# Completion waits on the Pool engine across the sample phase: padding memsets, query placement, gating and the low-part subtract

A Trainium2 kernel in raw Bass, reviewed for correctness before it was run.

## The reference

~~~python
import math
import jax, jax.numpy as jnp
from jax import lax
import numpy as np
D_MODEL = 1024
BATCH = 1
SEQ = 1024
DEPTH = 1
DEC_BATCH = 8
DEC_SEQ = 16
PAST_LEN = 1024
CHUNK = 64
HEAD_DIM = 64
WINDOW = 128
WIN_CHUNKS = WINDOW // CHUNK
WIN_ROWS = WIN_CHUNKS * CHUNK
BAND = (WIN_CHUNKS + 1) * CHUNK
A_HEADS = 8
A_KV_HEADS = 2
A_GROUP = A_HEADS // A_KV_HEADS
A_WIDTH = A_HEADS * HEAD_DIM
A_KV_COLS = A_KV_HEADS * HEAD_DIM
B_HEADS = 4
B_V_DIM = 2 * HEAD_DIM
B_WIDTH = B_HEADS * B_V_DIM
B_QK_COLS = B_HEADS * 2 * HEAD_DIM
MIX_WIDTH = A_WIDTH + B_WIDTH
PLE_DIM = 256
Q_BLOCK = 128
NORM_EPS = 1e-6
SUBLN_EPS = 1e-5
NEG_INF = -1e30
IN_SIZES = (A_WIDTH, A_KV_COLS, A_KV_COLS, A_WIDTH, B_QK_COLS, B_QK_COLS, B_WIDTH, B_WIDTH)
IN_COLS = sum(IN_SIZES)
SPLIT_AT = tuple(int(c) for c in np.cumsum(IN_SIZES)[:-1])
kernel_name = 'hymba_swa_sink_diffattn_alibi_streaming_step'
def rms_norm(x, g, eps=NORM_EPS):
    x32 = x.astype(jnp.float32)
    y = x32 * lax.rsqrt(jnp.mean(x32 * x32, axis=-1, keepdims=True) + eps)
    return y.astype(x.dtype) * g
def alibi_slopes(n):
    return jnp.exp2(-8.0 * jnp.arange(1, n + 1, dtype=jnp.float32) / n)
def lambda_init(layer):
    return 0.8 - 0.6 * math.exp(-0.3 * layer)
def split_in(h, w_in):
    B, S = h.shape[:2]
    qa, ka, va, za, qb, kb, vb, zb = jnp.split(h @ w_in, SPLIT_AT, axis=-1)
    return (qa.reshape(B, S, A_KV_HEADS, A_GROUP, HEAD_DIM),
            ka.reshape(B, S, A_KV_HEADS, HEAD_DIM),
            va.reshape(B, S, A_KV_HEADS, HEAD_DIM),
            za,
            qb.reshape(B, S, B_HEADS, 2, HEAD_DIM),
            kb.reshape(B, S, B_HEADS, 2, HEAD_DIM),
            vb.reshape(B, S, B_HEADS, B_V_DIM),
            zb)
def sink_softmax(logits, sink):
    m = jnp.maximum(jnp.max(logits, axis=-1, keepdims=True), sink)
    e = jnp.exp(logits - m)
    return e / (jnp.sum(e, axis=-1, keepdims=True) + jnp.exp(sink - m))
def window_attn_prompt(q, k, v, sinks):
    B, S = q.shape[:2]
    NC = S // CHUNK
    qc = q.reshape(B, NC, CHUNK, A_KV_HEADS, A_GROUP, HEAD_DIM)
    pad = ((0, 0), (WIN_CHUNKS, 0), (0, 0), (0, 0), (0, 0))
    kp = jnp.pad(k.reshape(B, NC, CHUNK, A_KV_HEADS, HEAD_DIM), pad)
    vp = jnp.pad(v.reshape(B, NC, CHUNK, A_KV_HEADS, HEAD_DIM), pad)
    kb = jnp.concatenate([kp[:, j:j + NC] for j in range(WIN_CHUNKS + 1)], axis=2)
    vb = jnp.concatenate([vp[:, j:j + NC] for j in range(WIN_CHUNKS + 1)], axis=2)
    s = jnp.einsum('bnikgd,bnjkd->bnkgij', qc, kb,
                   preferred_element_type=jnp.float32) * (HEAD_DIM ** -0.5)
    qi = jnp.arange(CHUNK)
    kj = jnp.arange(BAND)
    dist = jnp.abs(qi[:, None] + WIN_ROWS - kj[None, :]).astype(jnp.float32)
    bias = -alibi_slopes(A_HEADS).reshape(A_KV_HEADS, A_GROUP, 1, 1) * dist
    valid = (jnp.arange(NC)[:, None] * CHUNK - WIN_ROWS + kj[None, :]) >= 0
    s = jnp.where(valid[:, None, None, None, :], s + bias, NEG_INF)
    p = sink_softmax(s, sinks.astype(jnp.float32).reshape(A_KV_HEADS, A_GROUP, 1, 1))
    o = jnp.einsum('bnkgij,bnjkd->bnikgd', p.astype(v.dtype), vb)
    return o.reshape(B, S, A_WIDTH)
def window_attn_sample(q, k, v, ck, cv, sinks):
    Bd, T = q.shape[:2]
    kk = jnp.concatenate([ck, k], axis=1)
    vv = jnp.concatenate([cv, v], axis=1)
    s = jnp.einsum('bikgd,bjkd->bkgij', q, kk,
                   preferred_element_type=jnp.float32) * (HEAD_DIM ** -0.5)
    dist = jnp.abs(jnp.arange(T)[:, None] + WIN_ROWS
                   - jnp.arange(WIN_ROWS + T)[None, :]).astype(jnp.float32)
    s = s - alibi_slopes(A_HEADS).reshape(A_KV_HEADS, A_GROUP, 1, 1) * dist
    p = sink_softmax(s, sinks.astype(jnp.float32).reshape(A_KV_HEADS, A_GROUP, 1, 1))
    o = jnp.einsum('bkgij,bjkd->bikgd', p.astype(v.dtype), vv)
    return o.reshape(Bd, T, A_WIDTH), kk[:, -WIN_ROWS:], vv[:, -WIN_ROWS:]
def diff_lambda(lq1, lk1, lq2, lk2, layer):
    f = jnp.float32
    return (jnp.exp(jnp.sum(lq1.astype(f) * lk1.astype(f)))
            - jnp.exp(jnp.sum(lq2.astype(f) * lk2.astype(f))) + lambda_init(layer))
def diff_weighted_values(q, k, v, qpos, kpos, valid, lam):
    s = jnp.einsum('bihmd,bjhmd->bhmij', q, k,
                   preferred_element_type=jnp.float32) * (HEAD_DIM ** -0.5)
    dist = jnp.abs(qpos[:, None] - kpos[None, :]).astype(jnp.float32)
    s = s - alibi_slopes(B_HEADS)[:, None, None, None] * dist
    if valid is not None:
        s = jnp.where(valid, s, NEG_INF)
    p = jax.nn.softmax(s, axis=-1)
    a = p[:, :, 0] - lam * p[:, :, 1]
    return jnp.einsum('bhij,bjhe->bihe', a.astype(v.dtype), v)
def diff_attn_prompt(q, k, v, lam):
    B, S = q.shape[:2]
    NQB = S // Q_BLOCK
    qb = q.reshape(B, NQB, Q_BLOCK, B_HEADS, 2, HEAD_DIM).transpose(1, 0, 2, 3, 4, 5)
    kpos = jnp.arange(S)
    def block(args):
        qblk, n = args
        qpos = n * Q_BLOCK + jnp.arange(Q_BLOCK)
        valid = (kpos[None, :] // CHUNK) <= (qpos[:, None] // CHUNK)
        return diff_weighted_values(qblk, k, v, qpos, kpos, valid, lam)
    o = lax.map(block, (qb, jnp.arange(NQB)))
    return o.transpose(1, 0, 2, 3, 4).reshape(B, S, B_HEADS, B_V_DIM)
def diff_attn_sample(q, k, v, ck, cv, lam):
    Bd, T = q.shape[:2]
    P = ck.shape[1]
    kk = jnp.concatenate([ck.reshape(Bd, P, B_HEADS, 2, HEAD_DIM), k], axis=1)
    vv = jnp.concatenate([cv, v], axis=1)
    qpos = P + jnp.arange(T)
    kpos = jnp.arange(P + T)
    return diff_weighted_values(q, kk, vv, qpos, kpos, None, lam)
def diff_out(o, subln_g, layer):
    B, S = o.shape[:2]
    o = rms_norm(o, subln_g, SUBLN_EPS) * (1.0 - lambda_init(layer))
    return o.reshape(B, S, B_WIDTH)
def merge(oa, za, ob, zb, w_out):
    return jnp.concatenate([oa * jax.nn.silu(za), ob * jax.nn.silu(zb)], axis=-1) @ w_out
def finish(x, mix, p, post_g, w_gate, w_ple, ple_g):
    h = x + rms_norm(mix, post_g)
    return h + jax.nn.sigmoid(h @ w_gate) * rms_norm(p @ w_ple, ple_g)
def setup_inputs(seed: int = 0) -> dict:
    key = jax.random.key(seed)
    ks = jax.random.split(key, 24)
    f = jnp.float32
    n = lambda k, shape, s=1.0: (jax.random.normal(k, shape, f) * s).astype(f)
    return {
        'x_prompt': n(ks[0], (BATCH, SEQ, D_MODEL)),
        'x_sample': n(ks[1], (DEC_BATCH, DEC_SEQ, D_MODEL)),
        'cache_a_k': n(ks[2], (DEPTH, DEC_BATCH, WIN_ROWS, A_KV_HEADS, HEAD_DIM)),
        'cache_a_v': n(ks[3], (DEPTH, DEC_BATCH, WIN_ROWS, A_KV_HEADS, HEAD_DIM)),
        'cache_b_k': n(ks[4], (DEPTH, DEC_BATCH, PAST_LEN, B_HEADS, 2 * HEAD_DIM)),
        'cache_b_v': n(ks[5], (DEPTH, DEC_BATCH, PAST_LEN, B_HEADS, B_V_DIM)),
        'p_prompt': n(ks[6], (DEPTH, BATCH, SEQ, PLE_DIM)),
        'p_sample': n(ks[7], (DEPTH, DEC_BATCH, DEC_SEQ, PLE_DIM)),
        'pre_norm_g': 1.0 + n(ks[8], (DEPTH, D_MODEL), 0.05),
        'post_norm_g': 1.0 + n(ks[9], (DEPTH, D_MODEL), 0.05),
        'w_in': n(ks[10], (DEPTH, D_MODEL, IN_COLS), D_MODEL ** -0.5),
        'a_sinks': n(ks[11], (DEPTH, A_HEADS), 0.5),
        'b_lambda_q1': n(ks[12], (DEPTH, HEAD_DIM), 0.1),
        'b_lambda_k1': n(ks[13], (DEPTH, HEAD_DIM), 0.1),
        'b_lambda_q2': n(ks[14], (DEPTH, HEAD_DIM), 0.1),
        'b_lambda_k2': n(ks[15], (DEPTH, HEAD_DIM), 0.1),
        'b_subln_g': 1.0 + n(ks[16], (DEPTH, B_V_DIM), 0.05),
        'w_out': n(ks[17], (DEPTH, MIX_WIDTH, D_MODEL), MIX_WIDTH ** -0.5),
        'w_gate': n(ks[18], (DEPTH, D_MODEL, D_MODEL), D_MODEL ** -0.5),
        'w_ple': n(ks[19], (DEPTH, PLE_DIM, D_MODEL), PLE_DIM ** -0.5),
        'ple_norm_g': 1.0 + n(ks[20], (DEPTH, D_MODEL), 0.05),
    }
def reference(x_prompt, x_sample, cache_a_k, cache_a_v, cache_b_k, cache_b_v,
              p_prompt, p_sample, pre_norm_g, post_norm_g, w_in, a_sinks,
              b_lambda_q1, b_lambda_k1, b_lambda_q2, b_lambda_k2, b_subln_g,
              w_out, w_gate, w_ple, ple_norm_g):
    xp, xs = x_prompt, x_sample
    akp, avp, bkp, bvp = [], [], [], []
    aks, avs, bks, bvs = [], [], [], []
    for l in range(DEPTH):
        lam = diff_lambda(b_lambda_q1[l], b_lambda_k1[l], b_lambda_q2[l], b_lambda_k2[l], l)
        B, S = xp.shape[:2]
        qa, ka, va, za, qb, kb, vb, zb = split_in(rms_norm(xp, pre_norm_g[l]), w_in[l])
        oa = window_attn_prompt(qa, ka, va, a_sinks[l])
        ob = diff_out(diff_attn_prompt(qb, kb, vb, lam), b_subln_g[l], l)
        mix = merge(oa, za, ob, zb, w_out[l])
        xp = finish(xp, mix, p_prompt[l], post_norm_g[l], w_gate[l], w_ple[l], ple_norm_g[l])
        akp.append(ka[:, S - WIN_ROWS:])
        avp.append(va[:, S - WIN_ROWS:])
        bkp.append(kb.reshape(B, S, B_HEADS, 2 * HEAD_DIM))
        bvp.append(vb)
        Bd, T = xs.shape[:2]
        qa, ka, va, za, qb, kb, vb, zb = split_in(rms_norm(xs, pre_norm_g[l]), w_in[l])
        oa, nak, nav = window_attn_sample(qa, ka, va, cache_a_k[l], cache_a_v[l], a_sinks[l])
        ob = diff_out(diff_attn_sample(qb, kb, vb, cache_b_k[l], cache_b_v[l], lam), b_subln_g[l], l)
        mix = merge(oa, za, ob, zb, w_out[l])
        xs = finish(xs, mix, p_sample[l], post_norm_g[l], w_gate[l], w_ple[l], ple_norm_g[l])
        aks.append(nak)
        avs.append(nav)
        bks.append(kb.reshape(Bd, T, B_HEADS, 2 * HEAD_DIM))
        bvs.append(vb)
    return (xp, xs,
            jnp.stack(akp), jnp.stack(avp), jnp.stack(bkp), jnp.stack(bvp),
            jnp.stack(aks), jnp.stack(avs), jnp.stack(bks), jnp.stack(bvs))
_drawn_inputs = setup_inputs
def setup_inputs(seed=0):
    import zlib
    import numpy as np
    out = dict(_drawn_inputs(seed))
    spreads = {}
    factors = {'a_sinks': 5.123, 'b_lambda_q2': 8.0, 'ple_norm_g': 3.191}
    for name, (base, spread) in spreads.items():
        noise = np.random.default_rng([zlib.crc32(name.encode()), seed]).standard_normal(out[name].shape)
        drawn = base * np.exp(spread * noise) if base else spread * noise
        out[name] = __import__('jax').numpy.asarray(drawn.astype(out[name].dtype))
    for name, factor in factors.items():
        out[name] = (out[name] * factor).astype(out[name].dtype)
    return out
~~~

## The kernel before

This version failed with a data race:

~~~text
RaceCondition: Serialization hazard (Pool instruction with Q7 core 4 writing SBUF partitions 64-79 then Pool instruction with Q7 core 0 writing SBUF partitions 64-79): the earlier instruction is Pool instruction #164 and engine Pool is only synchronized with Pool instructions through #162 when the current instruction issues; two Q7 cores both reading, or both writing, the same 16 SBUF partitions at the same time can corrupt data and hang the Pool engine (seen on trn2 hardware). Make the Pool engine wait for the earlier instruction's completion before it issues the current one.
Earlier instruction:
I-4849 :  PL Memset out=[dt.float32@smp_prob1_set+1040:[[1280, 128], [1, 96]]] mode=Const constant=0  update:S[smp_padded]++1
Current instruction:
I-4853 :  PL TensorCopy out=[dt.float32@sample_q_slot_b0_set+8208:[[128, 64], [32, 4], [1, 16]]] in=[dt.float32@qo_set+595488:[[9216, 64], [1152, 4], [1, 16]]]  update:S[sample_q_ready]++1
~~~

Parts that the change does not touch are left out, as marked.

~~~python
from contextlib import ExitStack
import numpy as np
import concourse.bass as bass
from concourse import mybir
F32 = mybir.dt.float32
F32R = mybir.dt.float32r
ALU = mybir.AluOpType
ACT = mybir.ActivationFunctionType
AX_X = mybir.AxisListType.X
P = 128
D = 1024
KT = D // P
SEQ = 1024
NT = SEQ // P
DEC = 8
DSEQ = 16
TOK = SEQ + DEC * DSEQ
TT = TOK // P
NCH = 3
RUN = TOK // NCH
PAST = 1024
CHUNK = 64
NCHUNK = SEQ // CHUNK
BAND = 3 * CHUNK
WIN = 2 * CHUNK
HD = 64
AG = 4
BH = 4
PLE = 256
PKT = PLE // P
ROWS = 5 * P
LAMBDA_INIT = 0.2
EPS = 1e-6
SUB_EPS = 1e-5
MASKED = -1e30
HIGHEST = 3e38
SCALE = HD ** -0.5
NZ = 8
NKV = 5
NQ = 8
NB_IN = NZ + 2 * NKV + NQ
G_KV = NZ // 2
G_Q = G_KV + NKV
G_IN = NB_IN // 2
# ... lines 45 to 47 left out
def pipeline(eng, lags, pieces, period):
# ... lines 49 to 60 left out
    for last, steps in pieces:
        start = min(first - (-(most + 2) // period), last)
        if last - start == 1:
            start = last
# ... lines 65 to 76 left out
def encoder_step(nc, xT, pT, w_in, w_out, w_gate, w_ple, gains, lam_in, sinks, tables,
                 kb_cache, vb_cache, ka_cache, va_cache, yT, kT_out, vT_out, rolled_k, rolled_v):
    z_dram = nc.dram_tensor("z_scratch", [NZ, P, TOK], F32, kind="Internal").ap()
    vnew_dram = nc.dram_tensor("v_new_scratch", [DEC * DSEQ, ROWS], F32, kind="Internal").ap()
    with ExitStack() as whole:
        qo = whole.enter_context(nc.sbuf_tensor("qo", [P, 8, TOK], F32))
        consts = whole.enter_context(nc.sbuf_tensor("consts", [P, 2 * P], F32))
        ident = consts[:, 0:P]
        ones = consts[:, P:2 * P]
        gain = whole.enter_context(nc.sbuf_tensor("gain", [P, gains.shape[1]], F32))
        g_pre, g_post, g_ple, g_sub = gain[:, 0:8], gain[:, 8:16], gain[:, 16:24], gain[:, 24:25]
        w_slot = [whole.enter_context(nc.sbuf_tensor(name, [P, KT, P], dtype))
                  for name, dtype in (("w_raw", F32), ("w_hi", F32R), ("w_lo", F32R))]
        with ExitStack() as attention:
            kT = attention.enter_context(nc.sbuf_tensor("kT", [P, 5, TOK], F32))
            v_tok = attention.enter_context(nc.sbuf_tensor("v_tok", [P, TT, ROWS], F32))
# ... lines 93 to 95 left out
            arena = attention.enter_context(nc.sbuf_tensor("arena", [P, 2 * BH * PAST], F32))
            ahead = Ahead(nc, attention, kT, v_tok, arena, diff_q.neg_lam, sinks, tables, kb_cache, vb_cache, ka_cache, va_cache, vnew_dram)
            window_q, sample_q = WindowQ(nc, attention, qo), SampleQ(nc, attention, qo)
            with ExitStack() as prompt:
                diff_o = prompt.enter_context(nc.sbuf_tensor("diff_o", [P, BH * NT, P], F32))
# ... lines 101 to 104 left out
class Maker:
    def __init__(self, nc, ctx, phase):
        self.nc, self.ctx, self.phase = nc, ctx, phase
    def sb(self, name, shape, dtype=F32):
        return self.ctx.enter_context(self.nc.sbuf_tensor(f"{self.phase}_{name}", shape, dtype))
    def ps(self, name, shape):
        return self.ctx.enter_context(self.nc.psum_tensor(f"{self.phase}_{name}", shape, F32))
    def sem(self, name):
        return self.ctx.enter_context(self.nc.semaphore(f"{self.phase}_{name}"))
class Rsqrt:
    STEPS = 5
# ... lines 116 to 476 left out
class SampleQ:
# ... lines 478 to 486 left out
    PLACES = 4
# ... lines 488 to 495 left out
def diff_prompt(nc, ahead, diff_q, window_q, o, arena, qo, kT, v_tok, ident):
    with ExitStack() as ctx:
        mk = Maker(nc, ctx, "diff")
        slot, q_ready = diff_q.slot, diff_q.ready
        prob = [arena[:, 2 * SEQ * p:2 * SEQ * (p + 1)].rearrange("p (m k) -> p m k", m=2) for p in range(4)]
        turned = [mk.sb(f"turned{p}", [P, NT, P]) for p in range(2)]
# ... lines 502 to 516 left out
        PER_HEAD = banks_before[NT]
        def banks(t):
            return [(b, min(4, t + 1 - 4 * b)) for b in range(1 + (t >= 4))]
        block = ctx.enter_context(nc.Block())
        @block.sync
# ... lines 522 to 524 left out
        def _(pool):
# ... lines 526 to 530 left out
            stages(pool, BH, NT, [(0, place)])
            pool.wait_ge(q_ready, 2 * BH * NT)
            window_q.zero(pool)
            ahead.zero_own(pool)
# ... lines 535 to 539 left out
        def _(pe):
            def scores(h, t):
                for m in range(2):
                    pe.wait_ge(q_ready, 2 * (8 * h + t) + m + 1)
                    wait(pe, biased, 2 * (8 * h + t) + m - 1)
                    for c in range(0, (t + 1) * P, 512):
                        n = min(512, (t + 1) * P - c)
                        last = pe.matmul(score[m][:, c:c + n], slot[t % 2][m][:], kT[:, h + 1, c:c + n],
                                         start=True, stop=True)
# ... lines 549 to 569 left out
        def _(dve):
            dve.wait_ge(diff_q.strip_in, 16)
            def bias(h, t):
# ... lines 573 to 582 left out
                for m in range(2):
# ... lines 584 to 586 left out
                    dve.tensor_tensor_reduce(prob[t % 4][:, m, 0:n], score[m][:, 0:n], strip[:, SEQ - n:SEQ],
                                             1.0, HIGHEST, ALU.add, ALU.min,
                                             nmax[t % 2][:, m:m + 1]).then_inc(biased, 1)
            def weigh(h, t):
# ... lines 591 to 627 left out
def window_prompt(nc, ahead, window_q, sample_q, diff_o, qo, kT, v_tok, ident, g_sub):
    NORM = NCHUNK // 4
    with ExitStack() as ctx:
# ... lines 631 to 654 left out
        d_turn = mk.ps("d_turn", [P, 512])
        padded, nsink_done, scored = mk.sem("padded"), mk.sem("nsink_done"), mk.sem("scored")
        biased, max_ready, over_done = mk.sem("biased"), mk.sem("max_ready"), mk.sem("over_done")
        exp_done, den_done, inv_done = mk.sem("exp_done"), mk.sem("den_done"), mk.sem("inv_done")
# ... lines 659 to 674 left out
        def _(pool):
            for p in range(2):
                pool.memset(prob[p][:, :, (1 - p) * BAND:(1 - p) * BAND + CHUNK], 0.0).then_inc(padded, 1)
            pool.wait_ge(padded, 2)
            def place(g, r):
                if isinstance(g, int) and g == 0:
# ... lines 681 to 703 left out
                first = 1 if isinstance(g, int) and g == 0 else 0
                for b in range(first, 2):
                    wait(pe, (out_act, out_dve)[b], item)
                    for h in range(AG):
                        last = pe.transpose(blocks[:, b, h * P:(h + 1) * P],
                                            prob[r][:, h, b * P:(b + 1) * P], ident)
                last.then_inc(block_ready, 1)
            def average(g, r):
                item = 2 * g + r
                pe.wait_ge(out_act, item + 1)
                pe.wait_ge(out_dve, item + 1)
                wait(pe, o_done, item)
                first = 1 if isinstance(g, int) and g == 0 else 0
                for h in range(AG):
                    for b in range(first, 2):
                        last = pe.matmul(mixed[:, h * P:(h + 1) * P], turned[r][:, b, h * P:(h + 1) * P],
                                         v_tok[:, g - 1 + b, 0:P], start=(b == first), stop=(b == 1))
                last.then_inc(av_done, 1)
            def turn_o(g, r):
                item = 2 * g + r
                pe.wait_ge(o_done, item + 1)
                wait(pe, o_out, 2 * item)
                for h in range(AG):
                    last = pe.transpose(o_turn[:, h * P:(h + 1) * P], o[r][:, h, :], ident)
                last.then_inc(o_turned, 1)
            def turn_diff(g, r):
                j = 2 * (g - NORM) + r
                pe.wait_ge(d_scaled, j + 1)
                wait(pe, d_out, j)
                for i in range(4):
                    last = pe.transpose(d_turn[:, i * P:(i + 1) * P], normed[:, i, :], ident)
                last.then_inc(d_turned, 1)
            pipeline(pe, (0, 1, 2, 3, 2), [(NORM, (scores, turn, average, turn_o, None)),
                                           (2 * NORM, (scores, turn, average, turn_o, turn_diff))], 2)
        @block.vector
        def _(dve):
            dve.wait_ge(ahead.band_in, 32)
            dve.wait_ge(padded, 2)
            dve.tensor_scalar(nsink[:], ahead.sink[:, 0:AG], -1.0, None, ALU.mult).then_inc(nsink_done, 1)
            dve.wait_ge(nsink_done, 1)
            dve.tensor_scalar(gain_sub[:], g_sub, 1.0 - LAMBDA_INIT, None, ALU.mult).then_inc(gain_done, 1)
            def bias(g, r):
                item = 2 * g + r
                col, n = seen(g, r)
                dve.wait_ge(scored, item + 1)
                wait(dve, block_ready, item - 1)
                dve.memset(waited[:], 0.0)
                for h in range(AG):
                    dve.tensor_tensor_reduce(prob[r][:, h, col:col + n],
                                             score[:, h // 2, (h % 2) * 256:(h % 2) * 256 + n],
                                             bias_tab[:, h, BAND - n:BAND], 1.0, HIGHEST, ALU.add, ALU.min,
                                             top[r][:, h:h + 1]).then_inc(biased, 1)
                dve.wait_ge(biased, AG * (item + 1))
                dve.tensor_tensor(nmax[r][:], top[r][:], nsink[:], ALU.min).then_inc(max_ready, 1)
                dve.wait_ge(max_ready, item + 1)
                dve.tensor_tensor(over[r][:], nmax[r][:], nsink[:], ALU.subtract).then_inc(over_done, 1)
            def total(g, r):
                item = 2 * g + r
                dve.wait_ge(exp_done, (AG + 1) * (item + 1))
                dve.tensor_tensor(den[r][:], norm[r][:], sink_e[r][:], ALU.add).then_inc(den_done, 1)
                dve.wait_ge(den_done, item + 1)
                dve.reciprocal(inv[r][:], den[r][:]).then_inc(inv_done, 1)
            def clear(g, r):
                item = 2 * g + r
                dve.wait_ge(block_ready, item + 1)
                dve.tensor_copy(turned[r][:, 1, :], blocks[:, 1, :]).then_inc(out_dve, 1)
            def take(g, r):
                item = 2 * g + r
                dve.wait_ge(av_done, item + 1)
                wait(dve, o_turned, item - 1)
                dve.tensor_tensor(o[r][:], mixed[:].rearrange("p (h c) -> p h c", h=AG),
                                  inv[r][:, :, None].to_broadcast([P, AG, P]), ALU.mult).then_inc(o_done, 1)
            def sum_diff(g, r):
                j = 2 * g + r
                dve.wait_ge(d_squared, j + 1)
                dve.reduce_sum(ssq[:, bass.ds(4 * j, 4)], squares[:], axis=AX_X).then_inc(d_summed, 1)
            def scale_diff(g, r):
                j = 2 * (g - NORM) + r
                if isinstance(g, int) and j == 0:
                    sub.invert(dve)
                wait(dve, d_turned, j)
                dve.tensor_tensor(normed[:], diff_o[:, bass.ds(4 * j, 4), :],
                                  sub.out[:, bass.ds(4 * j, 4), None].to_broadcast([P, 4, P]),
                                  ALU.mult).then_inc(d_scaled, 1)
            def mean_diff(g, r):
                if isinstance(g, int) and g == NORM and r == 0:
                    dve.wait_ge(d_summed, 2 * NORM)
                    sub.mean(dve, ssq[:])
            pipeline(dve, (3, 0, 1, 1, 1, 2), [(NORM, (take, bias, total, clear, sum_diff, None)),
                                               (2 * NORM, (take, bias, total, clear, mean_diff, scale_diff))], 2)
        @block.scalar
        def _(act):
            def exponent(g, r):
                item = 2 * g + r
                col, n = seen(g, r)
                act.wait_ge(over_done, item + 1)
                for h in range(AG):
                    act.activation(prob[r][:, h, col:col + n], prob[r][:, h, col:col + n], ACT.Exp, scale=-1.0,
                                   bias=nmax[r][:, h:h + 1], accum_out=norm[r][:, h:h + 1]).then_inc(exp_done, 1)
                act.activation(sink_e[r][:], over[r][:], ACT.Exp).then_inc(exp_done, 1)
            def clear(g, r):
                item = 2 * g + r
                act.wait_ge(block_ready, item + 1)
                if isinstance(g, int) and g == 0:
                    act.nop().then_inc(out_act, 1)
                else:
                    act.activation(turned[r][:, 0, :], blocks[:, 0, :], ACT.Copy).then_inc(out_act, 1)
            def store_o(g, r):
                item = 2 * g + r
                act.wait_ge(o_turned, item + 1)
                for m in range(2):
                    rows = slice(m * HD, (m + 1) * HD)
                    act.activation(qo[rows, 0:AG, bass.ds(item * CHUNK, CHUNK)],
                                   o_turn[:].rearrange("p (h c) -> p h c", h=AG)[rows, :, m * CHUNK:(m + 1) * CHUNK],
                                   ACT.Copy).then_inc(o_out, 1)
            def square_diff(g, r):
                j = 2 * g + r
                wait(act, d_summed, j)
                act.activation(squares[:], diff_o[:, bass.ds(4 * j, 4), :], ACT.Square).then_inc(d_squared, 1)
            def store_diff(g, r):
                j = 2 * (g - NORM) + r
                if isinstance(g, int) and j == 0:
                    act.wait_ge(gain_done, 1)
                act.wait_ge(d_turned, j + 1)
                act.activation(qo[:, BH + g - NORM, 512 * r:512 * r + 512], d_turn[:], ACT.Copy,
                               scale=gain_sub[:]).then_inc(d_out, 1)
            def root_diff(g, r):
                if isinstance(g, int) and g == NORM and r == 0:
                    sub.scalar(act)
            pipeline(act, (1, 0, 3, 0, 1, 2), [
                (NORM, (clear, exponent, store_o, square_diff, None, None)),
                (2 * NORM, (clear, exponent, store_o, None, root_diff, store_diff))], 2)
            act.wait_ge(o_out, 2 * NCHUNK)
            act.wait_ge(d_out, 2 * NORM)
def sample(nc, ahead, sample_q, w_out, w_slot, z_dram, qo, kT, ident):
    ROW = 2 * DSEQ
    NB_KEYS = PAST // P
    OWN, CACHE_A = NB_KEYS, NB_KEYS + 1
    FIRST_A = PAST + P - DSEQ
    PLACES = sample_q.PLACES
    with ExitStack() as ctx:
        mk = Maker(nc, ctx, "smp")
        kb, vb, ka, va, own = ahead.kb, ahead.vb, ahead.ka, ahead.va, ahead.own
        nsink = mk.sb("nsink", [P, 1])
        row_coef = mk.sb("row_coef", [P, 1])
        slot_b, slot_a, q_ready = sample_q.slot_b, sample_q.slot_a, sample_q.ready
        z = mk.sb("z", [P, SEQ])
        prob = [mk.sb(f"prob{p}", [P, PAST + 2 * P]) for p in range(2)]
        turned = [mk.sb(f"turned{p}", [P, NB_KEYS + 2, P]) for p in range(2)]
        waited = mk.sb("waited", [P, 1])
        o_b, o_a = mk.sb("o_b", [P, P]), mk.sb("o_a", [P, P])
        top, nmax, over = mk.sb("top", [P, 1]), mk.sb("nmax", [P, 2]), mk.sb("over", [P, 1])
        norm = mk.sb("norm", [P, 3])
        den = mk.sb("den", [P, 2])
        inv = [mk.sb(f"inv{p}", [P, 2]) for p in range(2)]
        coef = [mk.sb(f"coef{p}", [P, 1]) for p in range(2)]
        score = mk.ps("score", [P, 3, 512])
        blocks = mk.ps("blocks", [P, 3, 512])
        mixed = mk.ps("mixed", [P, 512])
        post = mk.ps("post", [P, 512])
        score_b = score[:].rearrange("p b c -> p (b c)")[:, 0:PAST + DSEQ]
        score_a = score[:, 2, P:P + WIN + DSEQ]
        mixed_b, mixed_a = mixed[:, 0:P], mixed[:, P:2 * P]
        post_b, post_a = post[:, 0:P], post[:, P:2 * P]
        z_in, w_in, w_hi_done, w_lo_done = mk.sem("z_in"), mk.sem("w_in"), mk.sem("w_hi_done"), mk.sem("w_lo_done")
        rows_done, scored, z_sample_in = mk.sem("rows_done"), mk.sem("scored"), mk.sem("z_sample_in")
        padded, biased, max_ready, over_done = mk.sem("padded"), mk.sem("biased"), mk.sem("max_ready"), mk.sem("over_done")
        exp_done, den_done, inv_done = mk.sem("exp_done"), mk.sem("den_done"), mk.sem("inv_done")
        coef_done, block_ready = mk.sem("coef_done"), mk.sem("block_ready")
        out_act, out_dve = mk.sem("out_act"), mk.sem("out_dve")
        av_done, o_done, posted = mk.sem("av_done"), mk.sem("o_done"), mk.sem("posted")
        stored, gated = mk.sem("stored"), mk.sem("gated")
        block = ctx.enter_context(nc.Block())
        @block.sync
        def _(sp):
            def load_z(i):
                wait(sp, gated, i)
                sp.dma_start(z[:], z_dram[i][:, 0:SEQ]).then_inc(z_in, 16)
            sp.dma_start(w_slot[0][:], w_out[0]).then_inc(w_in, 16)
            load_z(0)
            for i in range(2, DEC):
                sp.wait_ge(scored, i - 1)
                ahead.load_keys(sp, i, i % 2)
                sp.wait_ge(av_done, i - 1)
                ahead.load_values(sp, i, i % 2)
                load_z(i - 1)
            load_z(DEC - 1)
            sp.wait_ge(w_lo_done, 1)
            sp.dma_start(w_slot[0][:],
                         z_dram[:, :, SEQ:TOK].rearrange("b p t -> p b t")).then_inc(z_sample_in, 16)
            sp.wait_ge(z_sample_in, 16)
        @block.gpsimd
        def _(pool):
            for p in range(2):
                pool.memset(prob[p][:, PAST + DSEQ:FIRST_A], 0.0).then_inc(padded, 1)
            def gate(i):
                pool.wait_ge(z_in, 16 * (i + 1))
                pool.tensor_tensor(qo[:, i, 0:SEQ], qo[:, i, 0:SEQ], z[:], ALU.mult).then_inc(gated, 1)
            for i in range(2, DEC):
                pool.wait_ge(scored, i - 1)
                sample_q.place(pool, i, i % 2)
                gate(i - 2)
            for i in range(DEC - 2, DEC):
                gate(i)
            pool.wait_ge(w_hi_done, 1)
            pool.tensor_tensor(w_slot[2][:], w_slot[0][:], w_slot[1][:].bitcast(F32),
                               ALU.subtract).then_inc(w_lo_done, 1)
            pool.wait_ge(gated, DEC)
            pool.wait_ge(w_lo_done, 1)
        @block.tensor
        def _(pe):
            def scores(i):
                r = i % 2
                own_tokens = slice(SEQ + i * DSEQ, SEQ + (i + 1) * DSEQ)
                pe.wait_ge(ahead.kb_in[r], 32 * (i // 2 + 1))
                pe.wait_ge(q_ready, PLACES * (i + 1))
                wait(pe, biased, 2 * i)
                for c in range(3):
                    n = 512 if c < 2 else DSEQ
                    for h in range(BH):
                        rows = slice(h * ROW, (h + 1) * ROW)
                        keys = kb[r][:, h, c * 512:(c + 1) * 512] if c < 2 else kT[:, h + 1, own_tokens]
                        pe.matmul(score[rows, c, 0:n], slot_b[r][:, rows], keys, start=True, stop=True)
                pe.matmul(score_a[:, 0:DSEQ], slot_a[r][:], kT[:, 0, own_tokens], start=True, stop=True)
                pe.matmul(score_a[:, DSEQ:DSEQ + WIN], slot_a[r][:], ka[r][:],
                          start=True, stop=True).then_inc(scored, 1)
            def turn(i):
                pe.wait_ge(exp_done, 3 * (i + 1))
                if i < 2:
                    pe.wait_ge(padded, i + 1)
                wait(pe, out_act, 2 * i)
                wait(pe, out_dve, i)
                for j in range(3):
                    for k in range(4 * j, min(4 * j + 4, NB_KEYS + 2)):
                        last = pe.transpose(blocks[:, j, (k % 4) * P:(k % 4 + 1) * P],
                                            prob[i % 2][:, k * P:(k + 1) * P], ident)
                    last.then_inc(block_ready, 1)
            def average(i):
                r = i % 2
                pe.wait_ge(ahead.vb_in[r], 64 * (i // 2 + 1))
                pe.wait_ge(out_act, 2 * (i + 1))
                pe.wait_ge(out_dve, i + 1)
                wait(pe, o_done, 2 * i)
                for k in range(NB_KEYS + 1):
                    for h in range(BH):
                        rows = slice(h * ROW, (h + 1) * ROW)
                        values = vb[r][:, k, h * P:(h + 1) * P] if k < OWN else own[r][:, (h + 1) * P:(h + 2) * P]
                        pe.matmul(mixed_b[rows], turned[r][:, k, rows], values, start=(k == 0), stop=(k == OWN))
                pe.matmul(mixed_a, turned[r][:, CACHE_A, :], va[r][:], start=True, stop=False)
                pe.matmul(mixed_a, turned[r][:, OWN, :], own[r][:, 0:P], start=False, stop=True).then_inc(av_done, 1)
            def put(i):
                pe.wait_ge(o_done, 2 * (i + 1))
                wait(pe, stored, 3 * i)
                pe.matmul(post_b, o_b[:], ahead.pick[:], start=True, stop=True)
                pe.transpose(post_a, o_a[:], ident).then_inc(posted, 1)
            for i in range(DEC):
                scores(i)
                if i >= 2:
                    put(i - 2)
                if i >= 1:
                    turn(i - 1)
                    average(i - 1)
            turn(DEC - 1)
            put(DEC - 2)
            average(DEC - 1)
            put(DEC - 1)
        @block.vector
        def _(dve):
            dve.wait_ge(ahead.sample_in, 64)
            dve.tensor_scalar(nsink[:], ahead.sink[:, AG:AG + 1], -1.0, None, ALU.mult).then_inc(rows_done, 1)
            dve.scalar_tensor_tensor(out=row_coef[:], in0=ahead.is_map[:, 1:2], scalar=ahead.neg_lam[:, 0:1],
                                     in1=ahead.is_map[:, 0:1], op0=ALU.mult, op1=ALU.add).then_inc(rows_done, 1)
            dve.wait_ge(rows_done, 2)
            def bias(i):
                dve.wait_ge(scored, i + 1)
                wait(dve, exp_done, 3 * i)
                wait(dve, block_ready, 3 * (i - 1))
                dve.memset(waited[:], 0.0)
                dve.tensor_tensor_reduce(prob[i % 2][:, 0:PAST + DSEQ], score_b, ahead.bias_b[:], 1.0, HIGHEST,
                                         ALU.add, ALU.min, nmax[:, 0:1]).then_inc(biased, 1)
                dve.tensor_tensor_reduce(prob[i % 2][:, FIRST_A:PAST + 2 * P], score_a, ahead.bias_a[:], 1.0, HIGHEST,
                                         ALU.add, ALU.min, top[:]).then_inc(biased, 1)
                dve.wait_ge(biased, 2 * (i + 1))
                dve.tensor_tensor(nmax[:, 1:2], top[:], nsink[:], ALU.min).then_inc(max_ready, 1)
                dve.wait_ge(max_ready, i + 1)
                dve.tensor_tensor(over[:], nmax[:, 1:2], nsink[:], ALU.subtract).then_inc(over_done, 1)
            def factors(i):
                dve.wait_ge(exp_done, 3 * (i + 1))
                dve.tensor_copy(den[:, 0:1], norm[:, 0:1]).then_inc(den_done, 1)
                dve.tensor_tensor(den[:, 1:2], norm[:, 1:2], norm[:, 2:3], ALU.add).then_inc(den_done, 1)
                dve.wait_ge(den_done, 2 * (i + 1))
                dve.reciprocal(inv[i % 2][:], den[:]).then_inc(inv_done, 1)
                dve.wait_ge(inv_done, i + 1)
                dve.tensor_tensor(coef[i % 2][:], inv[i % 2][:, 0:1], row_coef[:], ALU.mult).then_inc(coef_done, 1)
            def clear(i):
                dve.wait_ge(block_ready, 3 * (i + 1))
                wait(dve, av_done, i - 1)
                dve.tensor_copy(turned[i % 2][:, 8:10, :],
                                blocks[:, 2, 0:2 * P].rearrange("p (k c) -> p k c", k=2)).then_inc(out_dve, 1)
            def take(i):
                dve.wait_ge(av_done, i + 1)
                wait(dve, posted, i)
                dve.wait_ge(coef_done, i + 1)
                dve.tensor_scalar(o_b[:], mixed_b, coef[i % 2][:, 0:1], None, ALU.mult).then_inc(o_done, 1)
                dve.tensor_scalar(o_a[:], mixed_a, inv[i % 2][:, 1:2], None, ALU.mult).then_inc(o_done, 1)
            for i in range(DEC):
                if i >= 2:
                    take(i - 2)
                bias(i)
                if i >= 1:
                    clear(i - 1)
                factors(i)
            take(DEC - 2)
            clear(DEC - 1)
            take(DEC - 1)
        @block.scalar
        def _(act):
            act.wait_ge(w_in, 16)
            act.activation(w_slot[1][:], w_slot[0][:], ACT.Copy).then_inc(w_hi_done, 1)
            def exponent(i):
                act.wait_ge(over_done, i + 1)
                wait(act, den_done, 2 * i)
                act.activation(prob[i % 2][:, 0:PAST + DSEQ], prob[i % 2][:, 0:PAST + DSEQ], ACT.Exp, scale=-1.0,
                               bias=nmax[:, 0:1], accum_out=norm[:, 0:1]).then_inc(exp_done, 1)
                act.activation(prob[i % 2][:, FIRST_A:PAST + 2 * P], prob[i % 2][:, FIRST_A:PAST + 2 * P], ACT.Exp,
                               scale=-1.0, bias=nmax[:, 1:2], accum_out=norm[:, 1:2]).then_inc(exp_done, 1)
                act.activation(norm[:, 2:3], over[:], ACT.Exp).then_inc(exp_done, 1)
            def clear(i):
                wait(act, av_done, i - 1)
                for j in range(2):
                    act.wait_ge(block_ready, 3 * i + j + 1)
                    act.activation(turned[i % 2][:, 4 * j:4 * j + 4, :],
                                   blocks[:, j, :].rearrange("p (k c) -> p k c", k=4), ACT.Copy).then_inc(out_act, 1)
            def store(i):
                tokens = slice(SEQ + i * DSEQ, SEQ + (i + 1) * DSEQ)
                act.wait_ge(posted, i + 1)
                for m in range(2):
                    rows = slice(m * HD, (m + 1) * HD)
                    act.activation(qo[rows, 0:AG, tokens],
                                   post_a[rows, m * HD:(m + 1) * HD].rearrange("p (g t) -> p g t", g=AG),
                                   ACT.Copy).then_inc(stored, 1)
                act.activation(qo[:, BH:8, tokens],
                               post_b.rearrange("p (h x) -> p h x", x=ROW)[:, :, 0:DSEQ], ACT.Copy).then_inc(stored, 1)
            for i in range(DEC):
                exponent(i)
                if i >= 2:
                    store(i - 2)
                if i >= 1:
                    clear(i - 1)
            clear(DEC - 1)
            for i in range(DEC - 2, DEC):
                store(i)
            act.wait_ge(stored, 3 * DEC)
def merge(nc, w_slot, xT, pT, w_out, w_gate, w_ple, z_dram, yT, qo, ident, ones, g_sub, g_post, g_ple):
    NB = 8
    PLE0, GATE0, END = NB, 2 * NB, 3 * NB
    with ExitStack() as ctx:
        mk = Maker(nc, ctx, "mrg")
        a_hi, a_lo = mk.sb("a_hi", [P, KT, TOK], F32R), mk.sb("a_lo", [P, KT, TOK], F32R)
        mix = mk.sb("mix", [P, KT, TOK])
        x = qo
        p_emb = mk.sb("p_emb", [P, PKT, TOK])
        w_raw, w_hi, w_lo = weight_slots(mk, w_slot)
        work = [mk.sb(f"work{s}", [P, TOK]) for s in range(2)]
        total = mk.sb("total", [P, TOK])
        rms = mk.sb("rms", [P, TOK])
        gain_sub = mk.sb("gain_sub", [P, 1])
        z = w_raw[0]
        sample_o = qo[:, BH:8, SEQ:TOK]
        sub_norm = Rsqrt(mk, "sub", P, BH, P, SUB_EPS)
        mix_norm = Rsqrt(mk, "mix_norm", P, TT, D, EPS)
        ple_norm = Rsqrt(mk, "ple_norm", P, TT, D, EPS)
        acc = [mk.ps(f"acc{s}", [P, NCH, 512]) for s in range(2)]
        small = mk.ps("small", [P, 2, 512])
        w_in = [mk.sem(f"w_in{s}") for s in range(2)]
        x_in, p_in, y_out = mk.sem("x_in"), mk.sem("p_in"), mk.sem("y_out")
        sub_squared, sub_summed, sub_diag = mk.sem("sub_squared"), mk.sem("sub_summed"), mk.sem("sub_diag")
        sub_spread, sub_scaled = mk.sem("sub_spread"), mk.sem("sub_scaled")
        gain_done, gated, a_hi_done, a_lo_done = mk.sem("gain_done"), mk.sem("gated"), mk.sem("a_hi_done"), mk.sem("a_lo_done")
        w_hi_done, w_lo_done = mk.sem("w_hi_done"), mk.sem("w_lo_done")
        product = mk.sem("product")
        mix_out, ple_out = mk.sem("mix_out"), mk.sem("ple_out")
        ple_moved = mk.sem("ple_moved")
        squared, added = mk.sem("squared"), mk.sem("added")
        sums, diag_done, spread, rms_done = mk.sem("sums"), mk.sem("diag"), mk.sem("spread"), mk.sem("rms_done")
        normed, h_by_dve, h_by_pool = mk.sem("normed"), mk.sem("h_by_dve"), mk.sem("h_by_pool")
        h_hi_done, h_lo_done = mk.sem("h_hi"), mk.sem("h_lo")
        sigmoid, ple_scaled, ple_gated, y_done = mk.sem("sigmoid"), mk.sem("ple_scaled"), mk.sem("ple_gated"), mk.sem("y_done")
        def split_count(j):
            return j if j < PLE0 else j - GATE0 + NB
        def loads_of_slot(j):
            here = j // 2 + 1 if j < PLE0 else NB // 2 + 1 + (j >= GATE0) * ((j - GATE0) // 2 + 1)
            return here - (j % 2 == 0 if j < PLE0 or j >= GATE0 else j < PLE0 + NB // 2)
        BY_DVE = (0, 2)
        def wait_h(eng, j):
            if j in BY_DVE:
                eng.wait_ge(h_by_dve, 1 + BY_DVE.index(j))
            else:
                eng.wait_ge(h_by_pool, sum(i not in BY_DVE for i in range(j + 1)))
        def ple_weights(j):
            return w_raw[j // 4][:].rearrange("p (b k) c -> p b k c", k=PKT)[:, j % 4]
        block = ctx.enter_context(nc.Block())
        @block.sync
        def _(sp):
            sp.dma_start(w_raw[1][:], w_out[1]).then_inc(w_in[1], 16)
            for j in range(2, 4):
                if j == 2:
                    sp.wait_ge(gated, 2)
                else:
                    sp.wait_ge(w_lo_done, split_count(j - 2))
# ... lines 1114 to 1143 left out
        def _(act):
# ... lines 1145 to 1155 left out
            for k in range(KT):
                act.wait_ge(gated, 1 if k < AG else 2)
                act.activation(a_hi[:, k, :], qo[:, k, :], ACT.Copy).then_inc(a_hi_done, 1)
                if k == 0:
# ... lines 1160 to 1305 left out
        def _(dve):
# ... lines 1307 to 1310 left out
            dve.tensor_scalar(gain_sub[:], g_sub, 1.0 - LAMBDA_INIT, None, ALU.mult).then_inc(gain_done, 1)
            dve.tensor_tensor(qo[:, 0:AG, SEQ:TOK], qo[:, 0:AG, SEQ:TOK], z[:, 0:AG], ALU.mult).then_inc(gated, 1)
            dve.wait_ge(sub_summed, 1)
            sub_norm.mean(dve, small[:, 0, 0:BH])
# ... lines 1315 to 1326 left out
            dve.wait_ge(sub_scaled, 1)
            dve.tensor_tensor(sample_o, sample_o, z[:, BH:8], ALU.mult).then_inc(gated, 1)
            for k in range(3, KT):
                low(qo, a_hi_done, k, a_lo_done)
# ... lines 1331 to 1405 left out
def kernel(**inputs):
# ... lines 1407 to 1423 left out
    arrays = dict(
# ... lines 1425 to 1429 left out
        kb_cache=f["cache_b_k"][0].transpose(0, 3, 2, 1),
        vb_cache=f["cache_b_v"][0].reshape(DEC, PAST // P, P, BH * P).transpose(0, 2, 1, 3),
        ka_cache=f["cache_a_k"][0].reshape(DEC, WIN, P).transpose(0, 2, 1),
        va_cache=f["cache_a_v"][0].reshape(DEC, WIN, P),
    )
    arrays = {k: np.ascontiguousarray(v) for k, v in arrays.items()}
    tables = _tables()
    nc = _bacc.Bacc("TRN2", target_bir_lowering=False, num_devices=1)
    def dram(name, shape, kind):
        return nc.dram_tensor(name, list(shape), F32, kind=kind).ap()
    args = {k: dram(k, v.shape, "ExternalInput") for k, v in arrays.items()}
    table_args = {k: dram("table_" + k, v.shape, "ExternalInput") for k, v in tables.items()}
    outs = {"yT": (KT, P, TOK), "kT_out": (5, P, TOK), "vT_out": (5, P, TOK),
            "rolled_k": (DEC, P, WIN - DSEQ), "rolled_v": (DEC, WIN - DSEQ, P)}
    args.update({k: dram(k, s, "ExternalOutput") for k, s in outs.items()})
    encoder_step(nc, tables=table_args, **args)
# ... lines 1446 to 1450 left out
    for a in (k_all, v_all):
        new_a.append((a[SEQ - WIN:SEQ, 0:P].reshape(1, 1, WIN, 2, HD), a[SEQ:, 0:P].reshape(1, DEC, DSEQ, 2, HD)))
        new_b.append((a[:SEQ, P:].reshape(1, 1, SEQ, BH, P), a[SEQ:, P:].reshape(1, DEC, DSEQ, BH, P)))
    kept = (r["rolled_k"].transpose(0, 2, 1), r["rolled_v"])
    rolled = [np.concatenate([kept[i].reshape(1, DEC, WIN - DSEQ, 2, HD), new_a[i][1]], 2) for i in range(2)]
    return tuple(np.ascontiguousarray(a) for a in (
        y[:SEQ].reshape(1, SEQ, D), y[SEQ:].reshape(DEC, DSEQ, D),
        new_a[0][0], new_a[1][0], new_b[0][0], new_b[1][0], rolled[0], rolled[1], new_b[0][1], new_b[1][1]))
~~~

## The change

The sample phase runs two kinds of Pool instruction: full 128-partition work (padding memsets, z gating, the weight low part) and 64-partition copies that place the next sample's queries. The two kinds assign SBUF partitions to the Q7 cores differently, so Pool now waits for completion at every switch from one kind to the other. It uses the existing semaphores `padded`, `q_ready` and `gated`, and adds no new increments. The arithmetic and the data layout stay as they were.

~~~diff
--- before.py
+++ after.py
@@ -895,21 +895,25 @@
         @block.gpsimd
         def _(pool):
             for p in range(2):
                 pool.memset(prob[p][:, PAST + DSEQ:FIRST_A], 0.0).then_inc(padded, 1)
+            pool.wait_ge(padded, 2)
             def gate(i):
+                pool.wait_ge(q_ready, PLACES * min(i + 3, DEC))
                 pool.wait_ge(z_in, 16 * (i + 1))
                 pool.tensor_tensor(qo[:, i, 0:SEQ], qo[:, i, 0:SEQ], z[:], ALU.mult).then_inc(gated, 1)
             for i in range(2, DEC):
                 pool.wait_ge(scored, i - 1)
+                wait(pool, gated, i - 2)
                 sample_q.place(pool, i, i % 2)
                 gate(i - 2)
             for i in range(DEC - 2, DEC):
+                pool.wait_ge(gated, i)
                 gate(i)
+            pool.wait_ge(gated, DEC)
             pool.wait_ge(w_hi_done, 1)
             pool.tensor_tensor(w_slot[2][:], w_slot[0][:], w_slot[1][:].bitcast(F32),
                                ALU.subtract).then_inc(w_lo_done, 1)
-            pool.wait_ge(gated, DEC)
             pool.wait_ge(w_lo_done, 1)
         @block.tensor
         def _(pe):
             def scores(i):
~~~

## The check

The check is the build for the chip, then a run in the instruction-level simulator with its race detector on. The run must end, and the outputs must be finite and agree with the reference within bounds. The ways it can end:

A. it passes
B. a data race: two accesses to the same memory (SBUF, PSUM or DRAM) that nothing orders, a PSUM bank conflict among them
C. a semaphore race: a wait that different increments can meet, or an increment or clear that is not ordered with a wait and can change what the wait sees
D. deadlock or hang: instructions wait on each other for ever, whether the build finds the cycle, the simulator stops, or the run times out
E. NaN or inf turns up in an output or on the way
F. wrong values: finite, but they differ from the reference by more than the check allows
G. a read of memory that was never written or still holds another tile's data, or an access out of bounds
H. the build refuses the kernel: no space, an operand or instruction that the hardware rules do not allow, or a check of the builder such as low-precision accumulation
I. the chip stops the program with an error

## The review, before the run

**The hazard.** The reported copy writes at offset 8208 = 64·128 + 16 and reads at 595488 = 64·9216 + 5664. It therefore covers partitions 64–127 on both sides, and the message gives partitions 64–79 to core 0. A 128-partition instruction gives those partitions to core 4. The Trainium skill's GPSIMD Engine Reference says consecutive Pool instructions are no barrier between cores, so each change of mapping here needs a completion wait or an explicit drain.

**Every change of mapping in `sample`.**
- Memsets to place(2): `pool.wait_ge(padded, 2)`. Only the two memsets increment this semaphore, so 2 means both are done.
- place(j+2) to gate(j): `pool.wait_ge(q_ready, PLACES * min(i + 3, DEC))`. PE's `PLACES * (i + 1)` fixes four increments per sample. Samples 0 and 1 are placed before this block, which gives 8. gate(0) asks for 12, the count after place(2). gate(5) asks for 32, the count after place(7). gate(6) and gate(7) are clamped to 32.
- gate(i-3) to place(i): `wait(pool, gated, i - 2)`. At i=3 one gate has been issued and 1 is required. At i=7 five have been issued and 5 are required. At i=2 the value is 0, and the padding wait covers that case.
- gate(5) to gate(6) to gate(7) to the subtract: all use 128 partitions. They are ordered by `pool.wait_ge(gated, i)` with 6 and 7, then `gated` at DEC.
- Inside one place: by the reported copy and the matching `slice(m * HD, ...)` idiom, the half-partition copies start at 0 or 64. Cores 0–3 own either half in all of them, so no partition changes core.
- Block entry: the old message has Pool synchronised through #162, which covers everything before memsets #163 and #164. Places 0 and 1 are therefore already ordered. At the exit, `w_lo_done` is still waited on.

**Semaphore races.** Pool alone increments `padded`, `q_ready` and `gated` in this block. Each new wait asks for exactly the number issued so far, so no later increment can meet it. PE's `padded` wait of i+1 relies on in-order completion on one engine, as the other engines' waits do.

**Deadlock.** Every new wait is for a Pool instruction already issued ahead of it in the same queue.
- gate(j) still needs `z_in` at 16(j+1). SP's load_z(j) needs `gated` at j and, for j from 1 to 6, `av_done` at j, which is average(j-1).
- place(i) follows gate(i-3), so it needs at most average(i-4). PE finishes average(i-2) before scores(i), so there is no cycle.
- The tail has load_z(7) waiting for `gated` 7, which gate(6) supplies. The subtract needs `w_hi_done`, which ACT issues first.

**Buffers shared with other engines.**
- place(i) overwrites slot i%2 after `scored` ≥ i-1, so scores(i-2) has finished reading it.
- ACT's store(i) writes sample tokens of `qo` only after scores(i), which waited for place(i). Gates write columns 0:SEQ, which are disjoint from the sample tokens.
- `z` has one load in flight: load_z(i) waits for `gated` i, and gate(i) waits for the load.
- SP overwrites `w_slot[0]` only after `w_lo_done`.
- `prob` columns 1040:1136 come from the memsets. DVE writes 0:1040 and 1136:1280, so all ten transposed blocks are initialised.

**PSUM.** score 3 banks + blocks 3 + mixed 1 + post 1 = 8. Reuse is held by `biased`, `out_act`/`out_dve`, `o_done` and `stored`. B's accumulation groups sit in separate 32-partition quadrants, and A's group starts after they stop.

**Build and numerics.** There is no new operand, tile or semaphore. `PLACES`, `q_ready` and `wait` are all in scope. The values are unchanged.

**Least trust.** Pool's stream in `merge` is not shown, and the earlier run stopped before reaching it. The same hazard would appear there if it mixed half-partition work starting at partition 64 with full-partition work and nothing ordered the two. The tiles visible there span all P partitions, so a mixture is unlikely. The unseen body of `SampleQ.place` comes next, though the dump and PE's counts pin it down well.

Chances: A 0.81, B 0.10, C 0.02, D 0.02, E 0.01, F 0.02, G 0.01, H 0.01, I 0.00.

Forecast: A

## The result

The version passed the check.

## Why

The fault in the earlier version was a clash of partitions, not of bytes. The printed message pairs a memset of `smp_prob1_set` with a copy into `sample_q_slot_b0_set`, two different tensors. The memset covers 128 partitions, so Q7 core 4 writes 64–79. The copy covers 64 partitions starting at 64 (8208 = 64·128 + 16), so core 0 writes 64–79. At that point Pool was synchronised only through #162, and the memset is #164.

**Padding to placement.** `pool.wait_ge(padded, 2)` now stands between the two. Only the two memsets raise this phase's `padded` (`smp_padded`) in the code shown, so 2 means that both are complete. A wait for 1 would leave the second memset, the one in the message, unordered with the copy (not run).

**Placement to gate.** The copy printed in the message covers half the partitions, and the gate covers all of them. `pool.wait_ge(q_ready, PLACES * min(i + 3, DEC))` asks for the count after place(i+2): 12 for gate(0), 32 for gate(5). Nothing else in the code shown orders this pair, because `z_in` follows from the z loads, which do not wait for the placement just issued. With `i + 2` the last placement would be left uncovered. Without the `min`, gate(6) would ask for 36 when only 32 increments exist, and Pool would wait for ever. Neither slip was run.

**Gate to placement.** `wait(pool, gated, i - 2)` asks for 1 at i = 3 and 5 at i = 7, exactly the gates issued ahead of place(i) in Pool's queue. At `i - 1`, place(2) would wait for gate(0), which stands behind it in the same queue. At `i - 3`, gate(i-3) could still be in flight (both not run).

**Waits that do not change the core mapping.** The tail gates and the subtract all cover 128 partitions, as each gate before them does. In the tail, `pool.wait_ge(gated, i)` is also implied already: load_z(i) has `wait(sp, gated, i)`, and gate(i) waits for that load through `z_in`. These waits and the earlier position of `pool.wait_ge(gated, DEC)` look like safety margin rather than part of the cure.

**No cycle.** Each new wait is for Pool instructions issued earlier in the same queue. A chain through SP and PE also ends. SP issues load_keys(i) after load_z(i-2), which waits for gate(i-3). That gate waits for place(i-1), which needs `scored` at i-2. That count is reached with scores(i-3), which PE issues well before scores(i), so this chain does not wait on itself.

**Values.** No operand or arithmetic instruction changed. The slot reuse that `pool.wait_ge(scored, i - 1)` guards is as it was before.

**What is not settled.** The first run stopped at its first hazard, so no run shows that the later switches would have been reported. No run leaves out one new wait at a time, so which of them are necessary rests on reasoning. The bodies of `SampleQ.place` and the helper `wait`, and Pool's stream in `merge`, are left out. Only the pass speaks for them.

## On a chip

The pass shows that the simulator's model of the Q7 cores finds no unordered pair; no chip run is shown. The tool message says that such a clash can corrupt data and hang the Pool engine, as seen on trn2 hardware, and the Trainium skill's GPSIMD Engine Reference prescribes a wait on the producer's completion semaphore for a related case, reading what another core has just written. Whether this kernel's timing on a chip exposes anything else is not settled by anything shown.

## The review in hindsight

The review forecast A, and the version passed. The deciding step was to read the message as a change of partition-to-core mapping and then to list "Every change of mapping in `sample`", giving each switch its line and its numbers. The clamp in `PLACES * min(i + 3, DEC)` and the values 1 and 5 for `gated` were worked out rather than assumed. Its check that each wait asks for exactly the number already issued closes both the hang and the semaphore race for the new waits.

Two steps were thinner than the rest. The deadlock argument followed z and `av_done` but did not walk SP's queue from load_keys(i) back through load_z(i-2) to the gates, although that is one of the ways, beside `q_ready`, in which the new Pool waits reach PE. The chain does end, so the conclusion stands.

The review also listed the tail's `gated` waits beside the necessary ones without saying that load_z already implies them.

The place it trusted least, Pool's stream in `merge`, is left out above; the pass shows that it raised no hazard.

## What to carry to other kernels

When Pool instructions cover different partition ranges, work out which Q7 core serves each group of 16 partitions. Two instructions on unrelated tensors can clash when that mapping changes, as the first run showed. Put a completion wait or an explicit drain at every such switch that nothing already orders, including the switch back on the next trip of a loop, and check that it covers every earlier Pool instruction of the other mapping that may still be in flight. Where the semaphore counts only that engine's own instructions, check each wait against the increments already issued: fewer can leave work in flight, and more makes the engine wait on itself.
